# A change to a kernel

A Trainium2 kernel in raw Bass. Each change is traced through the code before it is run; then its result is given, and at the end why.

## The inputs

From the reference program:

~~~python
D_MODEL = 1024
BATCH = 1
SEQ = 256
DEPTH = 2
N_EVEN = (DEPTH + 1) // 2
N_ODD = DEPTH // 2
N_Q_HEADS = 8
N_KV_HEADS = 2
HEAD_DIM = 64
Q_GROUP = N_Q_HEADS // N_KV_HEADS
WINDOW = 128
ATTN_BLOCK = 128
ALIBI_MAX = 8.0
CONV_WIDTH_B = D_MODEL // 2
CONV_GROUPS_B = 8
CONV_K_B = 3
Q_DIM = N_Q_HEADS * HEAD_DIM
KV_DIM = N_KV_HEADS * HEAD_DIM
EVEN_IN = Q_DIM + 2 * KV_DIM + 3 * CONV_WIDTH_B
EVEN_MIX = Q_DIM + CONV_WIDTH_B
EVEN_SPLITS = (Q_DIM, Q_DIM + KV_DIM, Q_DIM + 2 * KV_DIM, Q_DIM + 2 * KV_DIM + CONV_WIDTH_B, Q_DIM + 2 * KV_DIM + 2 * CONV_WIDTH_B)
LRU_WIDTH = D_MODEL
LRU_HEADS = 8
LRU_HEAD_DIM = LRU_WIDTH // LRU_HEADS
CONV_K_C = 4
LRU_C = 8.0
D_FF = (D_MODEL * 7) // 2
N_EXPERTS = 8
TOP_K = 2
MOE_BLOCK = 128
NORM_EPS = 1e-6
NEG_INF = -1e30
ROPE_THETA = 10000.0
Q_BLOCK = 128
BIG = 1e9
NSA_HEADS = 8
NSA_KV_GROUPS = 2
NSA_HEADS_PER_GROUP = NSA_HEADS // NSA_KV_GROUPS
CMP_BLOCK = 32
CMP_STRIDE = 16
CMP_HIDDEN = 256
SLC_BLOCK = 64
SLC_TOPK = 16
def setup_inputs(seed=0):
    out = dict(first_inputs(seed))
    for name, value in second_inputs(seed + 1).items():
        if name != "x":
            out[name + "_2"] = value
    return out
def setup_inputs(seed=0):
    import zlib
    import numpy as np
    out = dict(_drawn_inputs(seed))
    spreads = {}
    factors = {'hy_q_gain': 6.118,
     'hy_k_gain': 2.854,
     'rg_gate_a_b': 50.456,
     'rg_gate_x_b': 28.748,
     'cmp_pos_k_2': 32.298,
     'cmp_pos_v_2': 3.238,
     'diff_lk1_2': 5.555,
     'diff_lk2_2': 8.0,
     'sgu_norm_2': 7.964,
     'b_merge_2': 8.0,
     'hy_sinks': 8.0,
     'diff_subln_2': 2.954}
    for name, (base, spread) in spreads.items():
        noise = np.random.default_rng([zlib.crc32(name.encode()), seed]).standard_normal(out[name].shape)
        drawn = base * np.exp(spread * noise) if base else spread * noise
        out[name] = __import__('jax').numpy.asarray(drawn.astype(out[name].dtype))
    for name, factor in factors.items():
        out[name] = (out[name] * factor).astype(out[name].dtype)
    return out
~~~

## The kernel

This version passes the check below. Parts that the changes do not touch are left out, as marked.

~~~python
import math
from contextlib import ExitStack
import numpy as np
import concourse.bass as bass
from concourse import mybir
F32 = mybir.dt.float32
I32 = mybir.dt.int32
U32 = mybir.dt.uint32
ACT = mybir.ActivationFunctionType
ALU = mybir.AluOpType
AX = mybir.AxisListType
P = 128
D = 1024
KT = D // P
T = 256
# ... lines 16 to 19 left out
SLOTS = 6
SLOTW = 2048
COLS = 256
NEXP = 8
NCMP = 15
CAP = 96
STEPS_1 = 3584 // COLS
STEPS_2 = 2816 // COLS
MCOLS = 512
STEPS_M = 3584 // MCOLS
MOE_SLOTS = 6 * STEPS_M
# ... lines 31 to 74 left out
def fused_two_blocks(nc, ins, out):
    L2 = ins["w_in_2"].shape[0]
    JOB = job_starts(L2)
    SLOT = slot_starts(L2)
    with ExitStack() as ctx:
        def sb(name, shape, dt=F32):
            return ctx.enter_context(nc.sbuf_tensor(name, shape, dt))
        sems = {}
        def sem(name):
            if name not in sems:
                sems[name] = ctx.enter_context(nc.semaphore(name))
            return sems[name]
# ... lines 87 to 91 left out
        TT = sb("heads_feat", [P, 6144])
        SG = sb("merge_gates", [P, 6144])
        GT = sb("gelu_tmp", [P, 2048])
        SC = sb("scores", [P, 2, 4, T])
# ... lines 96 to 119 left out
        ps = ctx.enter_context(nc.psum_tensor("ps", [P, 8, 512], F32))
# ... lines 121 to 124 left out
        hcur = TT[:, 2048:2048 + KT * CAP].rearrange("p (k c) -> p k c", k=KT)
        gcur = TT[:, 3072:3072 + T]
        ycur = TT[:, 4096:4096 + D]
        yfeat = TT[:, 5120:5120 + KT * CAP].rearrange("p (d c) -> p d c", d=KT)
# ... lines 129 to 138 left out
        HBS = SC[:, 1, :, :].rearrange("p a b -> p (a b)")[:, 0:4 * CAP].rearrange("p (f c) -> p f c", f=4)
# ... lines 140 to 144 left out
        THS = GT[:, 0:4 * CAP]
        AAS = GT[:, 1024:1024 + 4 * CAP]
# ... lines 147 to 208 left out
        for base, rows in ((0, rows_a), (P, rows_b)):
            r = base
            for name, n in rows:
# ... lines 212 to 247 left out
        def fill_slot(l, c):
            first = FILL["blocks"]
            return SLOT[f"fill_a{l}"] + c if c < first else SLOT[f"fill_b{l}"] + c - first
        def w_slot(q):
            return ring[:, q % SLOTS, :]
        def chunk(w, c0, n=COLS):
            return w.rearrange("(k p) n -> p k n", p=P)[:, :, bass.ds(c0, n)]
        def load_rows(engine, tile, base, rows, name):
            for n, count in rows:
# ... lines 257 to 262 left out
        def _(sp):
            def load(q, src, shape=None, ecount=None):
                if ecount is not None or q >= SLOTS:
                    sp.wait_ge(sem("slots_used"), q - SLOTS + 1 + (0 if ecount is None else ecount))
                dst = w_slot(q)
                if shape is not None:
                    dst = dst.rearrange("p (k n) -> p k n", k=shape)
                sp.dma_start(dst, src).then_inc(sem(f"slot_in{q % SLOTS}"), 16)
            def columns(name, w, starts):
                for i, c0 in enumerate(starts):
                    load(SLOT[name] + i, chunk(w, c0), KT)
            def up(w, e, s):
                if e is None:
                    return chunk(w, s * COLS)
                return w[bass.ds(e * KT, KT), :, bass.ds(s * COLS, COLS)].rearrange("k p n -> p k n")
            def down(w, e, s, steps):
                r = (s if e is None else e * steps + s) * COLS
                return w[bass.ds(r, COLS), :].rearrange("(f p) n -> p f n", p=P)
            def experts(wg, wu, wd):
                q0 = SLOT["moe"]
                def columns_of(w, e, s, j):
                    return w[bass.ds(e * KT + 4 * j, 4), :, bass.ds(s * MCOLS, MCOLS)].rearrange("k p n -> p k n")
                def rows_of(e, s, j):
# ... lines 286 to 305 stand in the diff
                    ec = 0
                    def step(s, b, x):
                        load(b, up(wg, e, s), KT, x)
                        load(b + 1, up(wu, e, s), KT, x)
                        load(b + 2, down(wd, e, s - 1, steps), 2, x)
                    load(q0, up(wg, e, 0), KT, ec)
                    load(q0 + 1, up(wu, e, 0), KT, ec)
                    with sp.Fori(0, (steps - 1) // 2) as i:
                        for j in range(2):
                            step(i * 2 + 1 + j, q0 + 2 + 3 * j, ec + i * 6)
                    if (steps - 1) % 2:
                        step(steps - 1, q0 + 3 * (steps - 1) - 1, ec)
                    load(q0 + 3 * steps - 1, down(wd, e, steps - 1, steps), 2, ec)
                expert(None)
            def overflow(wg, wu, wd, steps):
                def put(q, src, k, extra, wait):
                    if wait:
                        sp.wait_ge(sem("slots_used_over"), q - SLOTS + 1 + extra)
                    sp.dma_start(w_slot(q).rearrange("p (k n) -> p k n", k=k), src).then_inc(
                        sem(f"slot_in_over{q % SLOTS}"), 16)
                sp.wait_ge(sem("slots_used"), SLOT["in0"])
                with sp.Fori(0, NEXP) as e:
                    sp.wait_ge(sem("ffn_out_over"), e + 1)
                    ec = e * (3 * steps)
                    put(0, up(wg, e, 0), KT, ec, False)
                    put(1, up(wu, e, 0), KT, ec, False)
                    def step(s, b, x):
                        put(b, up(wg, e, s), KT, x, b >= SLOTS)
                        put(b + 1, up(wu, e, s), KT, x, b + 1 >= SLOTS)
                        put(b + 2, down(wd, e, s - 1, steps), 2, x, b + 2 >= SLOTS)
                    step(1, 2, ec)
                    step(2, 5, ec)
                    with sp.Fori(0, (steps - 3) // 2) as i:
                        for j in range(2):
                            step(i * 2 + 3 + j, 8 + 3 * j, ec + i * 6)
                    for s in range(3 + (steps - 3) // 2 * 2, steps):
                        step(s, 3 * s - 1, ec)
                    put(3 * steps - 1, down(wd, e, steps - 1, steps), 2, ec, True)
                sp.wait_ge(sem("slots_used_over"), 3 * steps * NEXP)
            for t in range(TT_):
                sp.dma_start(X[:, t, :], ins["x"][0, t * P:(t + 1) * P, :]).then_inc(sem("x_in"), 16)
            load_rows(sp, col_a, 0, rows_a, "params_a_in")
# ... lines 348 to 350 left out
            sp.wait_ge(sem("slots_used"), SLOT["ffn0"] + 1)
            for a, n in enumerate(("rg_gate_a_w", "rg_gate_x_w")):
                sp.dma_start(RGW[:, a, :, :], ins[n][0].rearrange("h i j -> i h j")).then_inc(sem("rg_gates_in"), 16)
# ... lines 354 to 356 left out
            moe = (ins["moe_w_gate"][0].rearrange("e (k p) n -> (e k) p n", p=P),
                   ins["moe_w_up"][0].rearrange("e (k p) n -> (e k) p n", p=P),
                   ins["moe_w_down"][0].rearrange("e f n -> (e f) n"), STEPS_1)
            experts(*moe[:3])
            sp.wait_ge(sem("overflow_known"), 1)
            with sp.If(sp.value_load(over_i[0:1, 0:1], min_val=0, max_val=1) > 0):
                overflow(*moe)
            for l in range(L2):
                columns(f"in{l}", ins["w_in_2"][l], [COLS * c for c in range(5)] + [1304 + COLS * c for c in range(6)])
                def fills(cs):
                    for c in cs:
                        load(fill_slot(l, c), chunk(ins["w_in_2"][l], 1304 + COLS * (6 + c)) if c < N_Z else
                             chunk(ins["w_merge_2"][l], COLS * (c - N_Z)), KT)
                fills(range(FILL["blocks"]))
                for i, w in enumerate((ins["cmp_k_w1_2"][l], ins["cmp_v_w1_2"][l])):
                    for h in range(2):
                        load(SLOT[f"cmp{l}"] + 2 * i + h, chunk(w[h * D:(h + 1) * D, :], 0), KT)
                fills(range(FILL["blocks"], N_Z + 12))
                for n, i in enumerate(BRANCH_ORDER):
                    w = ins[("w_branch_a_2", "w_branch_b_2", "w_branch_c_2")[i]][l]
                    for h in range(2):
                        load(SLOT[f"branch{l}"] + 2 * n + h, chunk(w, 512 * h, 512), 4)
                columns(f"out{l}", ins["w_out_2"][l], [COLS * c for c in range(4)])
                ffn(f"ffn{1 + l}", ins["w_ffn1_2"][l], ins["w_ffn3_2"][l], ins["w_ffn2_2"][l], STEPS_2)
            for t in range(TT_):
                sp.wait_ge(sem("y_ready"), t + 1)
                sp.dma_start(out[0, t * P:(t + 1) * P, :], XN[:, t, :]).then_inc(sem("y_out"), 16)
            sp.wait_ge(sem("y_out"), 16 * TT_)
        @block.gpsimd
        def _(pool):
# ... lines 387 to 400 left out
            def rows():
                for l in range(L2):
                    v, sub = lrow(l)
                    for i, n in enumerate(("diff_lq1_2", "diff_lk1_2", "diff_lq2_2", "diff_lk2_2")):
                        row(v[:, i, :], ins[n][l], "rows_in")
                    row(sub, ins["diff_subln_2"][l], "rows_in")
                pool.dma_start(router_w[:, :, :], ins["moe_router"][0].rearrange("(k p) n -> p k n", p=P)).then_inc(
                    sem("rows_in"), 16)
                pool.dma_start(posi[:, :], ins["positions_2"].rearrange("o (t p) -> p (o t)", p=P),
                               allow_slow_non_contiguous=True).then_inc(sem("rows_in"), 16)
            powers, halves = [0], [0]
            def moe_consts():
                pool.wait_ge(sem("rg_z_ready"), 8)
                make(pool.iota(iotac, pattern=[[1, CAP]], base=0, channel_multiplier=0,
# ... lines 415 to 419 left out
            def power(out_, in_, name):
# ... lines 421 to 423 left out
                pool.tensor_tensor(out_, in_, mhalf[:, 0:in_.free_size()] if len(shape) == 2 else
# ... lines 425 to 454 left out
            def turn(name):
                if name == "norm":
                    t = halves[0] % 2
                    power(rstd[:, t:t + 1], ms[:, t:t + 1], name)
                    halves[0] += 1
                elif name == "hy_heads":
                    power(hrs, hms, name)
                else:
                    power(vrs, vms, name)
# ... lines 464 to 474 left out
        def _(pe):
            n_act, n_dve, n_slot = [0], [0], [0]
            def act_job(emit, slot_job=False):
# ... lines 478 to 480 left out
                emit(ps[:, n % 2, :]).then_inc(sem("slots_used" if slot_job else "act_full"), 1)
                n_act[0] += 1
            def dve_job(emit, slot_job=False):
# ... lines 484 to 486 left out
                emit(ps[:, 2 + n % 2, :]).then_inc(sem("slots_used" if slot_job else "dve_full"), 1)
                n_dve[0] += 1
            def slot():
                q = n_slot[0]
                pe.wait_ge(sem(f"slot_in{q % SLOTS}"), 16 * (q // SLOTS + 1))
# ... lines 492 to 552 left out
            def start_stage(i, half):
                h, n = h_of(i), n_act[0]
                banks = [ps[:, (n + j) % 2, :] for j in range(2)]
# ... lines 556 to 558 left out
                half(h, w[0], banks[0], 0, True)
# ... lines 560 to 562 left out
                half(h, w[1], banks[1], 0, False)
                half(h, w[0], banks[0], 1, True).then_inc(sem("slots_used"), 1)
                half(h, w[1], banks[1], 1, False).then_inc(sem("slots_used"), 1)
                n_act[0] += 2
            def out_stage(lhs):
                ws = []
                for t in range(TT_):
                    for c in range(4):
                        if t == 0:
                            ws.append(slot().rearrange("p (k n) -> p k n", k=KT))
                        for k in range(KT):
                            mm = pe.matmul(ps[:, 4 + 2 * t + c // 2, (c % 2) * COLS:(c % 2 + 1) * COLS],
                                           lhs(k, t, c == 0), ws[c][:, k, :], start=(k == 0), stop=(k == KT - 1))
                        if t == 1:
                            mm.then_inc(sem("slots_used"), 1)
                        elif c == 3:
                            mm.then_inc(sem("y_first_full"), 1)
            steps_done, experts_done = [0], [0]
            def landed(q, rounds, over=""):
                pe.wait_ge(sem(f"slot_in{over}{q % SLOTS}"), rounds * 16 + 16 * (q // SLOTS + 1))
                return w_slot(q)
            def gate_up(q, s, rounds, wait, rhs=hT, n=T, over=""):
                for b in range(2):
                    w = landed(q + b, rounds, over).rearrange("p (k n) -> p k n", k=KT)
                    if b == 0 and wait is not None:
                        pe.wait_ge(sem("hidden_ready" + over), wait)
                    bank = ps[:, 2 * (s % 2) + b, :]
# ... lines 590 to 593 left out
                    mm.then_inc(sem("slots_used" + over), 1)
            def down(q, s, rounds, ready, start, stop, over=""):
                w = landed(q, rounds, over).rearrange("p (f n) -> p f n", f=2)
                pe.wait_ge(sem("hidden_ready" + over), ready)
                for f in range(2):
                    for t in range(TT_):
                        for h in range(2):
                            mm = pe.matmul(ps[:, 4 + 2 * t + h, :], HB[:, s % 2, f, t * P:(t + 1) * P],
                                           w[:, f, h * 512:(h + 1) * 512],
                                           start=(start and f == 0), stop=(stop and f == 1))
                mm.then_inc(sem("slots_used" + over), 1)
            def down_last(q, s):
                qs = (q, q + 1)
                w = []
                for t in range(TT_):
                    for j in range(2):
                        if t == 0:
                            w.append(landed(qs[j], 0).rearrange("p (f n) -> p f n", f=2))
                            pe.wait_ge(sem("hidden_ready"), steps_done[0] + s + j + 1)
                        for f in range(2):
                            for h in range(2):
                                mm = pe.matmul(ps[:, 4 + 2 * t + h, :], HB[:, (s + j) % 2, f, t * P:(t + 1) * P],
                                               w[j][:, f, h * 512:(h + 1) * 512], start=False, stop=(j == 1 and f == 1))
                        if t == 1:
                            mm.then_inc(sem("slots_used"), 1)
                        elif j == 1:
                            mm.then_inc(sem("y_first_full"), 1)
            def ffn(name, steps, after):
                q0 = SLOT[name]
                assert q0 == n_slot[0]
                a0, y0 = steps_done[0], experts_done[0]
# ... lines 625 to 628 left out
                feature_half(h, w[0], ps[:, 0, :], 0, True)
                norm(after, 1)
                w.append(landed(q0 + 1, 0).rearrange("p (k n) -> p k n", k=KT))
                feature_half(h, w[1], ps[:, 1, :], 0, False)
                for b in range(2):
                    feature_half(h, w[b], ps[:, b, :], 1, b == 0).then_inc(sem("slots_used"), 1)
                gate_up(q0 + 2, 1, 0, a0 if a0 else None)
                if y0:
                    pe.wait_ge(sem("ffn_out"), y0)
                down(q0 + 4, 0, 0, a0 + 1, True, False)
                with pe.Fori(0, (steps - 3) // 2) as i:
                    for j in range(2):
                        s = 2 + j
                        gate_up(q0 + 3 * s - 1, s, i, a0 + s - 1 + i * 2)
                        down(q0 + 3 * s + 1, s - 1, i, a0 + s + i * 2, False, False)
                for s in range(2 + (steps - 3) // 2 * 2, steps):
                    gate_up(q0 + 3 * s - 1, s, 0, a0 + s - 1)
                    if s < steps - 1:
                        down(q0 + 3 * s + 1, s - 1, 0, a0 + s, False, False)
                down_last(q0 + 3 * steps - 2, steps - 2)
                n_slot[0] += 3 * steps
                steps_done[0] += steps
                experts_done[0] += 1
# ... lines 652 to 678 stand in the diff
                                    mm = pe.matmul(ps[c:c + 64, 4 + d // 4, (d % 4) * CAP:(d % 4 + 1) * CAP],
                                                   w[:, f, d * P + c:d * P + c + 64], HBS[:, 2 * j + f, :],
                                                   start=False, stop=(j == 1 and f == 1), skip_group_check=True)
# ... lines 682 to 688 stand in the diff
                def scatter(t, e):
# ... lines 690 to 721 stand in the diff
                with pe.Fori(0, NEXP) as e:
                    es, ea = e * (3 * steps // SLOTS), e * steps
                    pe.wait_ge(sem("ffn_out_over"), e + 1)
                    gate_up(0, 0, es, None, over=o)
                    gate_up(2, 1, es, None, over=o)
                    down(4, 0, es, ea + 1, True, False, o)
                    with pe.Fori(0, (steps - 2) // 2) as i:
                        for j in range(2):
                            s = 2 + j
                            x = ea + i * 2
                            gate_up(3 * s - 1, s, es + i, s - 1 + x, over=o)
                            down(3 * s + 1, s - 1, es + i, s + x, False, False, o)
                    down(3 * steps - 1, steps - 1, es, steps + ea, False, True, o)
            def ffn_drained():
                pe.wait_ge(sem("hidden_ready"), steps_done[0])
            units = [0]
            def attention(q_of, k_of, v_of, dv, kinds, between=None):
                u0 = units[0]
                todo = [(kd, t, g) for kd in range(kinds) for t in range(TT_) for g in range(2)]
                def scores(i):
                    kd, t, g = todo[i]
                    u = u0 + i
# ... lines 744 to 746 left out
                    for i_ in range(4):
                        h = HEAD_AT[4 * g + i_]
                        mm = pe.matmul(ps[:, 4 + 2 * (u % 2) + i_ // 2, (i_ % 2) * T:(i_ % 2) * T + nk],
# ... lines 750 to 753 left out
                if between is not None:
                    between(-1)
                for i, (kd, t, g) in enumerate(todo):
# ... lines 757 to 769 left out
                    if between is not None:
# ... lines 771 to 844 left out
            for half_ in range(2):
                pe.wait_ge(sem("selection_ready"), half_ + 1)
                for k in range(KT):
                    def gather(bank):
                        for t in range(TT_):
                            mm = pe.matmul(bank[:, 0:4 * CAP], XN[:, t, k * P:(k + 1) * P],
# ... lines 851 to 855 left out
            for e in range(NEXP):
                def turned(bank):
                    for t in range(TT_):
                        mm = pe.transpose(bank[0:CAP, t * P:(t + 1) * P], SELG[:, t, e, :], ident[:, :])
# ... lines 860 to 866 left out
            for l in range(L2):
# ... lines 868 to 894 left out
                def emit(bank):
                    for k in range(8):
                        for j in range(4):
# ... lines 898 to 900 left out
                            if k == 7 and j < 3:
                                mm.then_inc(sem("slots_used"), 1)
# ... lines 903 to 1009 left out
        def _(act):
            n_job = [0]
            n_full = [0]
            def drain(move, q=None):
                n = n_job[0]
                if q is None:
                    n_full[0] += 1
                    act.wait_ge(sem("act_full"), n_full[0])
                else:
                    act.wait_ge(sem("slots_used"), q + 1)
                move(ps[:, n % 2, :]).then_inc(sem("act_drained"), 1)
                n_job[0] += 1
            def copy(out_, in_):
                return act.activation(out_, in_, ACT.Copy)
# ... lines 1024 to 1028 left out
            def norm(first_sem, first, second_sem, second):
                act.wait_ge(sem(first_sem), first)
                sum_squares(0)
                act.wait_ge(sem("rstd_ready"), norm_powers[2 * norms[0]] + 1)
                act.activation(XN[:, 0, :], X[:, 0, :], ACT.Copy, scale=rstd[:, 0:1]).then_inc(sem("xn_ready"), 1)
                act.wait_ge(sem(second_sem), second)
                sum_squares(1)
                norms[0] += 1
            steps_done = [0]
            def step(s, q, ready, n=512, over=""):
                act.wait_ge(sem("slots_used" + over), q + 1)
                if ready is not None:
                    act.wait_ge(sem("gate_ready" + over), ready)
                act.activation(TH[:, s % 2, :], ps[:, 2 * (s % 2), 0:n], ACT.Tanh, scale=0.5).then_inc(
                    sem("tanh_ready" + over), 1)
            def ffn(name, steps):
                q0, a0 = SLOT[name], steps_done[0]
                step(0, q0, a0 - 1 if a0 else None)
                step(1, q0 + 2, a0 if a0 else None)
                with act.Fori(0, (steps - 2) // 2) as i:
                    for j in range(2):
                        s = 2 + j
                        step(s, q0 + 3 * s - 1 + i * 6, a0 + s - 1 + i * 2)
                for s in range(2 + (steps - 2) // 2 * 2, steps):
# ... lines 1053 to 1084 stand in the diff
                    es, ea = e * (3 * steps), e * steps
                    act.wait_ge(sem("ffn_out_over"), e + 1)
                    step(0, 0 + es, None, over=o)
                    step(1, 2 + es, None, over=o)
                    with act.Fori(0, (steps - 2) // 2) as i:
                        for j in range(2):
                            s = 2 + j
                            step(s, 3 * s - 1 + es + i * 6, s - 1 + ea + i * 2, over=o)
            units = [0]
            def attention(kinds, sinks=False, between=None):
                u0 = units[0]
                todo = [(kd, t, g) for kd in range(kinds) for t in range(TT_) for g in range(2)]
                def exps(i):
                    kd, t, g = todo[i]
                    u = u0 + i
                    nk = P * (t + 1)
                    act.wait_ge(sem("maxima_ready"), u + 1)
                    for h in range(4):
                        ins_ = act.activation(SC[:, u % 2, h, 0:nk], SC[:, u % 2, h, 0:nk], ACT.Exp,
                                              bias=nmx[:, u % 2, h:h + 1], accum_out=sm[:, u % 2, h:h + 1])
                    ins_.then_inc(sem("probs_ready"), 1)
                    if sinks:
                        act.activation(ske[:, u % 2, :], sks[:, u % 2, :], ACT.Exp).then_inc(sem("sinks_ready"), 1)
                exps(0)
                if between is not None:
                    between(-1)
                for i, (kd, t, g) in enumerate(todo):
# ... lines 1112 to 1118 left out
                    if between is not None:
# ... lines 1120 to 1124 left out
            def hy_in(i):
                c = HY_ORDER[i]
                if i < 3:
                    drain(lambda bank: copy(QKV[:, :, c * COLS:(c + 1) * COLS],
                                            bank.rearrange("p (t n) -> p t n", t=2)), SLOT["hy_in"] + i)
                else:
                    drain(lambda bank: copy(HYC[:, 2 * (c - 3):2 * (c - 3) + 2, :],
                                            bank.rearrange("p (m n) -> p m n", m=2)), SLOT["hy_in"] + i)
# ... lines 1133 to 1136 left out
            act.activation(HCOL[:, 0:na], COL[:, 0:na], ACT.Copy, scale=0.5).then_inc(sem("half_cols"), 1)
            act.activation(HCOL[:, P:P + nb], COL[:, P:P + nb], ACT.Copy, scale=0.5).then_inc(sem("half_cols"), 1)
# ... lines 1139 to 1149 left out
            def x_part(c):
                drain(lambda bank: copy(RX[:, 2 * c:2 * c + 2, 3:259], bank.rearrange("p (m n) -> p m n", m=2)),
                      SLOT["rg_x"] + c)
            def y_part(c):
                def move(bank):
                    copy(PJ[:, 512 * c:512 * c + 512], bank)
                    return act.activation(RG[:, 512 * c:512 * c + 512], bank, ACT.Square, scale=math.sqrt(0.044715))
                drain(move, SLOT["rg_y"] + c)
            def y_tanh(c):
                act.wait_ge(sem("rg_gelu_in"), c + 1)
                g = RG[:, 512 * c:512 * c + 512]
                act.activation(g, g, ACT.Tanh, scale=GELU_C).then_inc(sem("rg_gelu_tanh"), 1)
# ... lines 1162 to 1164 left out
            def gate_part(h):
                def gates_of(bank):
                    act.activation(TR[:, h, :], bank[:, 0:T], ACT.Tanh, scale=0.5, bias=half("rg_gate_a_b", h))
                    return act.activation(TI[:, h, :], bank[:, T:2 * T], ACT.Tanh, scale=0.5, bias=half("rg_gate_x_b", h))
# ... lines 1169 to 1172 left out
                act.activation(TA[:, h, :], TR[:, h, :], ACT.Exp, scale=n4sp[:, h:h + 1], bias=n4sp[:, h:h + 1])
                act.activation(SQ[:, h * T:(h + 1) * T], TR[:, h, :], ACT.Tanh, scale=sp4[:, h:h + 1],
# ... lines 1175 to 1188 left out
            for e in range(NEXP):
                drain(lambda bank: copy(GM[0:CAP, e * T:(e + 1) * T], bank[0:CAP, 0:T]))
            moe()
# ... lines 1192 to 1198 left out
            for l in range(L2):
                norm("x_first_ready" if l else "scatter_added", 3 + 2 * l if l else 2 * NEXP + 2, "ffn_out", 2 + l)
# ... lines 1201 to 1217 left out
                for c in range(11):
                    inputs(c, SLOT[f"in{l}"] + c)
                drain(lambda bank: act.activation(GA[:, :, :], bank[:, 0:48].rearrange("p (t n) -> p t n", t=2),
                                                  ACT.Tanh, scale=0.5))
                filled = [0]
                def fill(count):
                    for _ in range(count):
                        c = filled[0] - N_Z
                        def move(bank):
                            for m in range(2):
                                x = act.activation(SGv[:, 2 * c + m, :], bank[:, m * T:(m + 1) * T], ACT.Tanh,
                                                   scale=0.5, bias=half("b_merge_2", 24 * l + 2 * c + m))
                            return x
                        if c < 0:
                            def z_part(bank, i=filled[0]):
                                z = bank.rearrange("p (t n) -> p t n", t=2)
                                copy(PJ2[:, :, 2816 + COLS * i:2816 + COLS * (i + 1)], z)
                                return act.activation(GZ[:, :, COLS * i:COLS * (i + 1)], z, ACT.Square,
                                                      scale=math.sqrt(0.044715))
# ... lines 1237 to 1247 left out
                drain(lambda bank: copy(CR, bank[:, 0:COLS]), SLOT[f"cmp{l}"] + 3)
                def hidden(bank):
# ... lines 1250 to 1253 left out
                drain(hidden)
                act.wait_ge(sem("cmp_gelu_in"), l + 1)
                act.activation(GT[:, 256:376], GT[:, 256:376], ACT.Tanh, scale=GELU_C).then_inc(sem("cmp_gelu_tanh"), 1)
# ... lines 1257 to 1268 left out
                act.activation(GZ, GZ, ACT.Tanh, scale=GELU_C).then_inc(sem("sgu_gelu_tanh"), 1)
# ... lines 1270 to 1297 left out
        def _(dve):
# ... lines 1299 to 1305 left out
            def drain(move, q=None, extra=None):
                n = n_job[0]
                if q is None:
                    n_full[0] += 1
                    dve.wait_ge(sem("dve_full"), n_full[0])
                else:
                    dve.wait_ge(sem("slots_used"), q + 1)
                if extra is not None:
                    extra(ps[:, 2 + n % 2, :])
                move(ps[:, 2 + n % 2, :]).then_inc(sem("dve_drained"), 1)
                n_job[0] += 1
            norms, powers = [0], [0]
            def tt(o, a, b, op):
                return dve.tensor_tensor(o, a, b, op)
            def stt(o, a, s, b, op0, op1):
                return dve.scalar_tensor_tensor(out=o, in0=a, scalar=s, in1=b, op0=op0, op1=op1)
            def power(out_, sums, n, name, eps=EPS):
                dve.tensor_scalar(out_, sums, 1.0 / n, eps, ALU.mult, ALU.add).then_inc(sem("ms_ready"), 1)
# ... lines 1324 to 1330 left out
            def norm(gain, second=None):
# ... lines 1332 to 1337 left out
                if second is not None:
# ... lines 1339 to 1348 left out
            def y_half(t, scale):
                return stt(X[:, t, :], ps[:, 4 + 2 * t:6 + 2 * t, :].rearrange("p a b -> p (a b)"), scale, X[:, t, :],
                           ALU.mult, ALU.add)
            def first_half(scale):
                firsts[0] += 1
                dve.wait_ge(sem("y_first_full"), firsts[0])
                y_half(0, scale).then_inc(sem("x_first_ready"), 1)
            def out_stage(scale, name, gain):
                first_half(scale)
                def second():
                    dve.wait_ge(sem("slots_used"), SLOT[name] + 4)
                    y_half(1, scale).then_inc(sem("out_added"), 1)
                norm(gain, second)
            steps_done, outs_done = [0], [0]
            def step(s, q, done, n=512, over=""):
                p = s % 2
                dve.wait_ge(sem("tanh_ready" + over), done + 1)
                stt(AA[:, p, :], TH[:, p, :], 1.0, ps[:, 2 * p, 0:n], ALU.add, ALU.mult).then_inc(
                    sem("gate_ready" + over), 1)
                dve.wait_ge(sem("gate_ready" + over), done + 1)
                dve.wait_ge(sem("slots_used" + over), q + 2)
                h = HB[:, p, :, :].rearrange("p f t -> p (f t)")
                tt(h, AA[:, p, :], ps[:, 2 * p + 1, 0:n], ALU.mult).then_inc(sem("hidden_ready" + over), 1)
            def flush(gate, name, done):
                for t in range(TT_):
                    r = y_half(t, gate(t))
                r.then_inc(sem(name), 1)
                dve.wait_ge(sem(name), done)
            def ffn(name, steps):
                q0, a0 = SLOT[name], steps_done[0]
                step(0, q0, a0)
                step(1, q0 + 2, a0 + 1)
                with dve.Fori(0, (steps - 2) // 2) as i:
                    for j in range(2):
                        s = 2 + j
                        step(s, q0 + 3 * s - 1 + i * 6, a0 + s + i * 2)
                for s in range(2 + (steps - 2) // 2 * 2, steps):
                    step(s, q0 + 3 * s - 1, a0 + s)
                steps_done[0] += steps
                outs_done[0] += 1
                first_half(0.5)
                def second():
                    dve.wait_ge(sem("slots_used"), q0 + 3 * steps)
# ... lines 1392 to 1425 stand in the diff
                dve.wait_ge(sem("scatter_added"), 2 * NEXP + 2)
            def overflow(steps):
                o = "_over"
                dve.tensor_scalar(rank, rank, float(CAP), None, ALU.is_ge).then_inc(sem("beyond_cap"), 1)
                dve.wait_ge(sem("beyond_cap"), 1)
                tt(gates[:, :, :], gates[:, :, :], rank, ALU.mult).then_inc(sem("ffn_out_over"), 1)
                dve.wait_ge(sem("ffn_out_over"), 1)
                with dve.Fori(0, NEXP) as e:
                    es, ea = e * (3 * steps), e * steps
                    step(0, 0 + es, 0 + ea, over=o)
                    step(1, 2 + es, 1 + ea, over=o)
                    with dve.Fori(0, (steps - 2) // 2) as i:
                        for j in range(2):
                            s = 2 + j
                            step(s, 3 * s - 1 + es + i * 6, s + ea + i * 2, over=o)
                    dve.wait_ge(sem("slots_used_over"), 3 * steps + es)
                    flush(lambda t: gates[:, t, bass.ds(e, 1)], "ffn_out_over", e + 2)
            units = [0]
            def attention(kinds, mask_of, finish, sinks=False):
                u0 = units[0]
                todo = [(kd, t, g) for kd in range(kinds) for t in range(TT_) for g in range(2)]
                def masked(i):
# ... lines 1448 to 1455 left out
                    stt(s, ps[:, 4 + 2 * b:6 + 2 * b, :].rearrange("p a (c n) -> p (a c) n", c=2)[:, :, 0:nk],
# ... lines 1457 to 1509 left out
            for n in range(4):
# ... lines 1511 to 1513 left out
                for k in (1, 2):
                    link(stt(o, HYX[:, n, k:k + 256], COL[:, w + 4 * k + n:w + 4 * k + n + 1], o, ALU.mult, ALU.add))
# ... lines 1516 to 1524 left out
            def angles():
# ... lines 1526 to 1539 left out
                for c in (c1, c2, c3):
                    link(stt(ang, turns, -c, ang, ALU.mult, ALU.add))
# ... lines 1542 to 1564 left out
            link(stt(p_, p_, 2.0, s2_, ALU.mult, ALU.add))
# ... lines 1566 to 1580 left out
            def gelu_of(i):
                y, g = PJ[:, i * 512:(i + 1) * 512], RG[:, i * 512:(i + 1) * 512]
                dve.wait_ge(sem("act_drained"), JOB["rg_mix"] + RG_ORDER.index(f"y{i}") + 1)
                stt(g, g, 1.0, y, ALU.add, ALU.mult).then_inc(sem("rg_gelu_in"), 1)
# ... lines 1585 to 1641 left out
            dve.tensor_scalar(over_i[:, :], over_f, float(CAP), None, ALU.is_gt).then_inc(sem("overflow_known"), 1)
# ... lines 1643 to 1672 left out
            for l in range(L2):
# ... lines 1674 to 1730 left out
                dve.wait_ge(sem("act_drained"), JOB[f"hidden{l}_end"])
# ... lines 1732 to 1757 left out
                stt(GZ, GZ, 1.0, z, ALU.add, ALU.mult).then_inc(sem("sgu_gelu_in"), 1)
# ... lines 1759 to 1767 left out
                stt(z, GZ, 1.0, z, ALU.add, ALU.mult).then_inc(sem("sgu_z_ready"), 1)
# ... lines 1769 to 1777 left out
                for t in range(TT_):
                    stt(v[:, t, :], v[:, t, :], vrs[:, t, 0:1], sgn_row, ALU.mult, ALU.mult).then_inc(
# ... lines 1780 to 1820 left out
                for n, i in enumerate(BRANCH_ORDER):
# ... lines 1822 to 1825 left out
                    for c in range(4):
# ... lines 1827 to 1829 left out
                        drain(lambda bank: stt(tmp, g, 1.0, bank.rearrange("p (m t) -> p m t", m=2), ALU.add, ALU.mult),
# ... lines 1831 to 1838 left out
            for t in range(TT_):
# ... lines 1840 to 1843 left out
                stt(XN[:, t, :], X[:, t, :], rstd[:, t:t + 1], SG[:, 0:D], ALU.mult, ALU.mult).then_inc(sem("y_ready"), 1)
# ... lines 1845 to 1869 left out
~~~

## The check

Each version is built for the chip and then run in the instruction-level simulator with its race detector on. The run must end, and the outputs must be finite and agree with the reference within bounds. A version can fail by a data race, a semaphore race, a deadlock, NaN or inf, wrong values, a read of memory that it has not written, or a refusal by the build. The simulator fills memory that was never written with NaN and refuses most reads of bytes that still belong to an earlier tile.

## Change 1, to the kernel above

~~~diff
--- before.py
+++ after.py
@@ -286,20 +286,14 @@
                     return wd[bass.ds((e * (2 * STEPS_M) + s * 2 + j) * COLS, COLS), :].rearrange("(f p) n -> p f n", p=P)
                 with sp.Fori(0, NEXP) as e:
                     ec = e * MOE_SLOTS
-                    for j in range(2):
-                        load(q0 + j, columns_of(wg, e, 0, j), 4, ec)
-                    for j in range(2):
-                        load(q0 + 2 + j, columns_of(wu, e, 0, j), 4, ec)
-                    with sp.Fori(0, STEPS_M - 1) as i:
+                    with sp.Fori(0, STEPS_M) as i:
                         x = ec + i * 6
                         for j in range(2):
-                            load(q0 + 4 + j, columns_of(wg, e, i + 1, j), 4, x)
+                            load(q0 + j, columns_of(wg, e, i, j), 4, x)
                         for j in range(2):
-                            load(q0 + 6 + j, rows_of(e, i, j), 2, x)
+                            load(q0 + 2 + j, columns_of(wu, e, i, j), 4, x)
                         for j in range(2):
-                            load(q0 + 8 + j, columns_of(wu, e, i + 1, j), 4, x)
-                    for j in range(2):
-                        load(q0 + MOE_SLOTS - 2 + j, rows_of(e, STEPS_M - 1, j), 2, ec)
+                            load(q0 + 4 + j, rows_of(e, i, j), 2, x)
             def ffn(name, wg, wu, wd, steps):
                 q0 = SLOT[name]
                 def expert(e):
@@ -652,27 +646,30 @@
             def moe():
                 q0 = SLOT["moe"]
                 assert q0 == n_slot[0]
-                a0 = steps_done[0]
                 pe.wait_ge(sem("act_drained"), n_act[0])
                 pe.wait_ge(sem("dve_drained"), n_dve[0])
-                def columns_by_tokens(q, bank, rounds, name, wait):
+                def columns_by_tokens(q, banks, rounds, e):
                     for j in range(2):
                         w = landed(q + j, rounds).rearrange("p (k n) -> p k n", k=4)
-                        if j == 0:
-                            pe.wait_ge(sem(name), wait)
+                        if j == 0 and len(banks) == 1:
+                            pe.wait_ge(sem("gate_sums_read"), rounds + 1)
+                        elif j == 0:
+                            pe.wait_ge(sem("scatter_added"), e * 2 + 1)
+                        each = 4 // len(banks)
                         for m in range(4):
+                            out_ = ps[:, banks[m // each], m % each * CAP:(m % each + 1) * CAP]
                             for k in range(4):
                                 for c in (0, 64):
-                                    mm = pe.matmul(ps[c:c + 64, bank, m * CAP:(m + 1) * CAP],
-                                                   w[:, k, m * P + c:m * P + c + 64], hcur[:, 4 * j + k, :],
-                                                   start=(j == 0 and m == 0 and k == 0), stop=(j == 1 and k == 3),
-                                                   skip_group_check=True)
+                                    mm = pe.matmul(out_[c:c + 64], w[:, k, m * P + c:m * P + c + 64],
+                                                   hcur[:, 4 * j + k, :], start=(j == 0 and m % each == 0 and k == 0),
+                                                   stop=(j == 1 and k == 3), skip_group_check=True)
+                            if len(banks) == 2 and j == 1 and m == 1:
+                                mm.then_inc(sem("up_half_full"), 1)
                         mm.then_inc(sem("slots_used"), 1)
-                def down_wide(q, rounds, ready):
+                def down_wide(q, rounds):
                     for j in range(2):
                         w = landed(q + j, rounds).rearrange("p (f n) -> p f n", f=2)
-                        if j == 0:
-                            pe.wait_ge(sem("hidden_ready"), ready)
+                        pe.wait_ge(sem("expert_hidden"), rounds * 2 + 2 + j)
                         for f in range(2):
                             for d in range(KT):
                                 for c in (0, 64):
@@ -682,7 +679,7 @@
                         mm.then_inc(sem("slots_used"), 1)
                 def turn(e):
                     pe.wait_ge(sem("expert_out_copied"), e + 1)
-                    pe.wait_ge(sem("scatter_added"), e * 2 + 1)
+                    pe.wait_ge(sem("scatter_added"), e * 2 + 2)
                     for d in range(KT):
                         mm = pe.transpose(ps[0:CAP, 6 + d // 4, (d % 4) * P:(d % 4 + 1) * P], yfeat[:, d, :], ident[:, :])
                     mm.then_inc(sem("expert_out_turned"), 1)
@@ -690,32 +687,27 @@
                     if t == 0:
                         pe.wait_ge(sem("expert_rows_copied"), e + 1)
                         pe.wait_ge(sem("gate_matrix_ready"), e + 1)
-                    elif e is not NEXP:
-                        pe.wait_ge(sem("scatter_added"), e * 2 + 2)
-                    b = 4 if t == 1 and e is NEXP else 6
+                        pe.wait_ge(sem("scatter_added"), e * 2 + 1)
                     for h in range(2):
-                        mm = pe.matmul(ps[:, b + h, :], gcur[0:CAP, t * P:(t + 1) * P],
+                        mm = pe.matmul(ps[:, (6, 2)[t] + h, :], gcur[0:CAP, t * P:(t + 1) * P],
                                        ycur[0:CAP, h * 512:(h + 1) * 512], start=True, stop=True)
                     mm.then_inc(sem("scatter_full"), 1)
+                pe.wait_ge(sem("tokens_ready"), 1)
+                pe.wait_ge(sem("expert_sums_clear"), 1)
                 with pe.Fori(0, NEXP) as e:
-                    es, done = e * (MOE_SLOTS // SLOTS), a0 + e * STEPS_M
-                    pe.wait_ge(sem("tokens_ready"), e + 1)
-                    columns_by_tokens(q0, 0, es, "gate_ready", done)
+                    with pe.Fori(0, STEPS_M) as i:
+                        n = e * STEPS_M + i
+                        columns_by_tokens(q0, (0,), n, e)
+                        columns_by_tokens(q0 + 2, (1, 2), n, e)
+                        down_wide(q0 + 4, n)
+                    scatter(0, e)
+                    scatter(1, e)
+                    pe.wait_ge(sem("tokens_ready"), e + 2)
+                    pe.wait_ge(sem("expert_sums_clear"), e + 2)
                     turn(e)
-                    columns_by_tokens(q0 + 2, 2, es, "hidden_ready", done)
-                    pe.wait_ge(sem("expert_sums_clear"), e + 1)
-                    scatter(0, e)
-                    with pe.Fori(0, STEPS_M - 1) as i:
-                        columns_by_tokens(q0 + 4, 0, es + i, "gate_ready", done + 1 + i)
-                        down_wide(q0 + 6, es + i, done + 1 + i)
-                        columns_by_tokens(q0 + 8, 2, es + i, "hidden_ready", done + 1 + i)
-                    scatter(1, e)
-                    down_wide(q0 + MOE_SLOTS - 2, es, done + STEPS_M)
-                turn(NEXP)
                 scatter(0, NEXP)
                 scatter(1, NEXP)
                 n_slot[0] += MOE_SLOTS * NEXP
-                steps_done[0] += STEPS_M * NEXP
                 experts_done[0] += 1
             def overflow(steps):
                 o = "_over"
@@ -1053,32 +1045,25 @@
                     step(s, q0 + 3 * s - 1, a0 + s - 1)
                 steps_done[0] += steps
             def moe():
-                q0, a0 = SLOT["moe"], steps_done[0]
-                def rows(e):
+                q0 = SLOT["moe"]
+                def clear_sums():
+                    act.memzero(ps[:, 4:6, 0:4 * CAP]).then_inc(sem("expert_sums_clear"), 1)
+                act.memzero(ycur).then_inc(sem("expert_rows_copied"), 1)
+                clear_sums()
+                with act.Fori(0, NEXP) as e:
+                    with act.Fori(0, STEPS_M) as i:
+                        n = e * STEPS_M + i
+                        act.wait_ge(sem("slots_used"), q0 + 2 + n * 6)
+                        act.wait_ge(sem("gate_sums_read"), n + 1)
+                        act.activation(THS, ps[:, 0, 0:4 * CAP], ACT.Tanh, scale=0.5).then_inc(sem("gate_tanh"), 1)
+                    act.wait_ge(sem("slots_used"), q0 + MOE_SLOTS + e * MOE_SLOTS)
+                    act.activation(yfeat, ps[:, 4:6, 0:4 * CAP].rearrange("p a (d c) -> p a d c", d=4),
+                                   ACT.Copy).then_inc(sem("expert_out_copied"), 1)
+                    act.wait_ge(sem("expert_out_copied"), e + 1)
+                    clear_sums()
                     act.wait_ge(sem("expert_out_turned"), e + 1)
                     act.activation(ycur[0:CAP, :], ps[0:CAP, 6:8, :].rearrange("p a b -> p (a b)"),
                                    ACT.Copy).then_inc(sem("expert_rows_copied"), 1)
-                def tanh(used, done):
-                    act.wait_ge(sem("slots_used"), used)
-                    act.wait_ge(sem("gate_ready"), done)
-                    act.activation(THS, ps[:, 0, 0:4 * CAP], ACT.Tanh, scale=0.5).then_inc(sem("tanh_ready"), 1)
-                def clear_sums():
-                    act.memzero(ps[:, 4:6, 0:4 * CAP]).then_inc(sem("expert_sums_clear"), 1)
-                act.memzero(yfeat).then_inc(sem("expert_out_copied"), 1)
-                clear_sums()
-                with act.Fori(0, NEXP) as e:
-                    es, done = e * MOE_SLOTS, a0 + e * STEPS_M
-                    tanh(q0 + 2 + es, done)
-                    rows(e)
-                    with act.Fori(0, STEPS_M - 1) as i:
-                        tanh(q0 + 6 + es + i * 6, done + 1 + i)
-                    act.wait_ge(sem("slots_used"), q0 + MOE_SLOTS + es)
-                    act.activation(yfeat, ps[:, 4:6, 0:4 * CAP].rearrange("p a (d c) -> p a d c", d=4),
-                                   ACT.Copy).then_inc(sem("expert_out_copied"), 1)
-                    act.wait_ge(sem("expert_out_copied"), e + 2)
-                    clear_sums()
-                rows(NEXP)
-                steps_done[0] += STEPS_M * NEXP
             def overflow(steps):
                 o = "_over"
                 with act.Fori(0, NEXP) as e:
@@ -1392,34 +1377,44 @@
                     y_half(1, 0.5).then_inc(sem("ffn_out"), 1)
                 return second
             def moe():
-                q0, a0 = SLOT["moe"], steps_done[0]
+                q0 = SLOT["moe"]
                 dve.memset(gcur[0:CAP, :], 0.0).then_inc(sem("gate_matrix_ready"), 1)
+                for name in ("scatter_added", "gate_sums_read", "expert_hidden"):
+                    dve.engine_nop().then_inc(sem(name), 1)
+                hidden = HBS.rearrange("p f c -> p (f c)")
                 def added(t, e):
                     dve.wait_ge(sem("scatter_full"), e * 2 + t + 1)
-                    b = 4 if t == 1 and e is NEXP else 6
-                    y = ps[:, b:b + 2, :].rearrange("p a b -> p (a b)")
+                    y = ps[:, (6, 2)[t]:(8, 4)[t], :].rearrange("p a b -> p (a b)")
                     return tt(X[:, t, :], X[:, t, :], y, ALU.add)
-                dve.engine_nop().then_inc(sem("scatter_added"), 1)
-                with dve.Fori(0, NEXP) as e:
-                    es, done = e * MOE_SLOTS, a0 + e * STEPS_M
-                    def wide(used, done):
-                        dve.wait_ge(sem("tanh_ready"), done + 1)
-                        dve.wait_ge(sem("hidden_ready"), done)
-                        stt(AAS, THS, 1.0, ps[:, 0, 0:4 * CAP], ALU.add, ALU.mult).then_inc(sem("gate_ready"), 1)
-                        dve.wait_ge(sem("gate_ready"), done + 1)
-                        dve.wait_ge(sem("slots_used"), used)
-                        tt(HBS.rearrange("p f c -> p (f c)"), AAS, ps[:, 2, 0:4 * CAP], ALU.mult).then_inc(
-                            sem("hidden_ready"), 1)
+                def tokens(e):
                     dve.tensor_copy(hcur.rearrange("p k c -> p (k c)"), HG[:, bass.ds(e * (KT * CAP), KT * CAP)]).then_inc(
                         sem("tokens_ready"), 1)
-                    wide(q0 + 4 + es, done)
+                def steps(e):
+                    with dve.Fori(0, STEPS_M) as i:
+                        n = e * STEPS_M + i
+                        dve.wait_ge(sem("gate_tanh"), n + 1)
+                        dve.wait_ge(sem("expert_hidden"), n * 2 + 1)
+                        stt(AAS, THS, 1.0, ps[:, 0, 0:4 * CAP], ALU.add, ALU.mult).then_inc(sem("gate_sums_read"), 1)
+                        dve.wait_ge(sem("gate_sums_read"), n + 2)
+                        dve.wait_ge(sem("up_half_full"), n + 1)
+                        tt(hidden[:, 0:2 * CAP], AAS[:, 0:2 * CAP], ps[:, 1, 0:2 * CAP], ALU.mult).then_inc(
+                            sem("expert_hidden"), 1)
+                        dve.wait_ge(sem("slots_used"), q0 + 4 + n * 6)
+                        tt(hidden[:, 2 * CAP:4 * CAP], AAS[:, 2 * CAP:4 * CAP], ps[:, 2, 0:2 * CAP],
+                           ALU.mult).then_inc(sem("expert_hidden"), 1)
+                def collect(e):
                     added(0, e).then_inc(sem("scatter_added"), 1)
-                    with dve.Fori(0, STEPS_M - 1) as i:
-                        wide(q0 + 10 + es + i * 6, done + 1 + i)
                     added(1, e).then_inc(sem("scatter_added"), 1)
                     dve.tensor_copy(gcur[0:CAP, :], GM[0:CAP, bass.ds(e * T, T)]).then_inc(sem("gate_matrix_ready"), 1)
+                tokens(0)
+                with dve.Fori(0, NEXP - 1) as e:
+                    steps(e)
+                    tokens(e + 1)
+                    collect(e)
+                steps(NEXP - 1)
+                dve.engine_nop().then_inc(sem("tokens_ready"), 1)
+                collect(NEXP - 1)
                 added(0, NEXP).then_inc(sem("scatter_added"), 1)
-                steps_done[0] += STEPS_M * NEXP
                 outs_done[0] += 1
                 added(1, NEXP).then_inc(sem("ffn_out"), 1)
                 dve.wait_ge(sem("ffn_out"), outs_done[0])
~~~

### Trace

1. The hunks in order.
- SP `experts`: one loop of STEPS_M trips, six loads: wg at q0, q0+1, wu at q0+2, q0+3, wd at q0+4, q0+5.
- PE `columns_by_tokens`: gate into bank 0, up into banks 1 and 2. New semaphores `gate_sums_read`, `up_half_full`. `down_wide` waits on `expert_hidden` per j.
- PE `turn` waits `scatter_added` at e*2+2.
- PE `scatter`: t=0 to banks 6,7, t=1 to banks 2,3. New loop order; the `steps_done` increment is dropped.
- ACT `moe`: zeroes `ycur` instead of `yfeat`; new `gate_tanh`; increment dropped.
- DVE `moe`: three seeding nops, the product split in two halves, `tokens`, `steps`, `collect`; increment dropped.

2. Ring counts. STEPS_M = 3584/512 = 7, MOE_SLOTS = 42, n = 7e+i runs 0..55. SP waits `slots_used` >= q-6+1+42e+6i, the release of the slot six loads earlier. PE `landed(q, n)` waits 16n + 16(q//6+1), one round per trip, since each trip fills each ring slot once. PE increments `slots_used` six times per trip, 336 = 42*8 in total. The counts agree.

3. `steps_done`. All three engines drop it, and MoE no longer raises `tanh_ready`, `gate_ready` or `hidden_ready`. The later `ffn` counts therefore stay consistent.

4. Bank 0. `gate_sums_read` is seeded to 1, and stt of step n raises it to n+2. PE gate n waits n+1, so stt n-1 has read bank 0. Tanh n-1 precedes that stt through `gate_tanh`. ACT waits `slots_used` >= q0+2+6n and `gate_sums_read` >= n+1, which covers both bank 0 and the reuse of THS. At n=55 the waits are 56, and the semaphore reaches 57. Closed.

5. AAS and HBS. `expert_hidden` is seeded to 1, and step n raises it to 2n+2 and 2n+3. stt n waits 2n+1, so both products of step n-1 have read AAS. `down_wide` j=0 waits 2n+2 and reads `HBS[:, 0:2]`; j=1 waits 2n+3 and reads `HBS[:, 2:4]`, matching the halves. Is HBS overwritten while down n-1 reads it? The first product waits `up_half_full` n+1, raised by a later matmul. The Trainium skill, "TensorE: Matmul & The Clock Gate", states that matmuls start and end in program order, so down n-1 is complete.

6. Banks 1 and 2 in the up stage. each = 2, so m=0,1 go to bank 1 and m=2,3 to bank 2, columns 0:96 and 96:192. `start` is true at j=0, k=0, m=0 and m=2, once per partition half c. The second column group finds its bits cleared and overwrites. `up_half_full` fires after the last bank-1 matmul (j=1, m=1), and `slots_used` sits on a different matmul (m=3). DVE reads bank 1 while PE writes bank 2. Up n+1 follows down n j=1, which waited 2n+3, so both reads are finished. Closed.

7. Banks 2,3 in scatter. `scatter_added` is seeded to 1; `collect(e)` raises it to 2e+2 and 2e+3. `scatter(1,e)` has no wait. Bank 2 was last read by the second product of step 7e+6, covered by the down wait 2n+3. The previous `added(1,e-1)` is covered by `scatter(0,e)` waiting 2e+1. Up of expert e waits 2e+1 before writing bank 2. For NEXP the wait is 17, reached by `collect(7)`. Closed.

8. Banks 6,7. `scatter(0,e)` waits `expert_rows_copied` e+1: the memzero for e=0, the row copy of expert e-1 otherwise, so ACT has finished reading. `turn(e)` waits 2e+2, the end of `added(0,e)`. The row copy waits `expert_out_turned` e+1, which follows scatter(1,e), so `ycur` is free. `added(0,e)` reads after `scatter_full` 2e+1. For e=0 zeros of `gcur` meet zeros of `ycur`, both written. Scatter e+1 pairs GM[e] with expert e's rows.

9. Banks 4,5 and `yfeat`. The copy waits `slots_used` >= q0+42(e+1). `expert_out_copied` now has no seed, so copy e gives e+1, matching `turn(e)` and the ACT wait before the clear. PE waits `expert_sums_clear` 1 first, then e+2, before the next expert's down. Copy e+1 overwrites `yfeat` after ACT waited `expert_out_turned` e+1. `yfeat` is written before its first read.

10. `gcur`. The copy in `collect(e)` follows `added(1,e)`, which waited `scatter_full` 2e+2, so PE has read `gcur`. The memset against the first copy is ordered through `gate_matrix_ready`, scatter(0,0) and `scatter_full`.

11. `hcur`. Is `tokens(e+1)` ordered after PE's reads? It follows a DVE wait `slots_used` >= q0+4+6n with n = 7e+6, the end of the last up stage. PE reads after `tokens_ready` e+2. At e=7 the nop gives 9. `tokens(0)` has no wait, as before the change; the lines before `moe` are left out.

12. X. `added(0,e)` and `added(0,e+1)` are ordered through `scatter_added` 2e+3 and `scatter_full`. The final total is 1+16+1 = 18 = 2*NEXP+2, which matches both printed waits.

13. Deadlock. At the end of an expert, PE scatter needs only trip e-1 products. DVE does `tokens`, then waits `scatter_full`. ACT copies, clears, then waits for the turn, which needs the copy and `added(0,e)`, both reachable. No cycle.

14. Ambiguous waits. DVE waits `expert_hidden` 2n+1 on its own counter, and the next raise comes after that wait. PE's wait for 2n+2 can see 2n+3 land unordered, but both raises come from one in-order engine queue and the threshold names one instruction. `tokens_ready`, `scatter_added` and `gate_sums_read` each have one incrementing engine. The nop on `tokens_ready` carries no data; PE reads no `hcur` after it. The seed of `expert_hidden` orders only the first AAS write, against left-out code, where `hidden_ready` a0 stood before; ffn0's products were waited on by PE long before.

15. Build. DVE `steps` has a `Fori` inside a `Fori`, plus one with Python e = 7. Register expressions such as n*2+2+j are of the kind used in `overflow`, where `es + i` and `x = ea + i * 2` appear. Each DVE instruction has one PSUM input. `act.memzero(ycur)` writes fp32 SBUF. Register pressure cannot be counted from the printed lines.

16. Weighing. No certain fault was found. The riskiest new access is PE writing bank 2 for up after the scatter into banks 2,3, closed by `pe.wait_ge(sem("scatter_added"), e * 2 + 1)`. Next is the unguarded `scatter(1, e)`, closed by the `expert_hidden` wait in `down_wide`. Residual risk lies in a same-engine ordering report or a build limit. The forecast is a pass.

Verdict before the run: it passes the check (chance of passing: 80 in 100).

### Result

The version passed the check. It also gave the right result on a Trainium2 chip.

## Why change 1 passed

A near version failed with a data race:

~~~text
PsumBankConflict: PSUM bank conflict (core 0): DVE READ(ps) and the earlier PE WRITE(ps) both use PSUM bank 1, partitions 0-31, and nothing orders them: the earlier instruction is PE instruction #1422 and engine DVE is only synchronized with PE instructions through #1411.
Prior Instruction I-2359 :  PE Matmult out=[dt.float32@ps_set+800:[[4096, 64], [1, 96]]] in=[dt.float32@heads_feat_set+2528:[[6144, 128], [1, 96]], dt.float32@weight_ring_set+9088:[[12288, 128], [1, 64]]] start_tensor_calc=False stop_tensor_calc=False tile_size=(128, 64) tile_position=(0, 0) 
[cut]
~~~

From that version to this one:

~~~diff
--- before.py
+++ after.py
@@ -649,17 +649,20 @@
                 pe.wait_ge(sem("act_drained"), n_act[0])
                 pe.wait_ge(sem("dve_drained"), n_dve[0])
-                def columns_by_tokens(q, bank, rounds):
+                def columns_by_tokens(q, banks, rounds, e):
                     for j in range(2):
                         w = landed(q + j, rounds).rearrange("p (k n) -> p k n", k=4)
-                        if bank == 0 and j == 0:
+                        if j == 0 and len(banks) == 1:
                             pe.wait_ge(sem("gate_sums_read"), rounds + 1)
+                        elif j == 0:
+                            pe.wait_ge(sem("scatter_added"), e * 2 + 1)
+                        each = 4 // len(banks)
                         for m in range(4):
+                            out_ = ps[:, banks[m // each], m % each * CAP:(m % each + 1) * CAP]
                             for k in range(4):
                                 for c in (0, 64):
-                                    mm = pe.matmul(ps[c:c + 64, bank, m * CAP:(m + 1) * CAP],
-                                                   w[:, k, m * P + c:m * P + c + 64], hcur[:, 4 * j + k, :],
-                                                   start=(j == 0 and m == 0 and k == 0), stop=(j == 1 and k == 3),
-                                                   skip_group_check=True)
-                            if bank == 1 and j == 1 and m == 1:
+                                    mm = pe.matmul(out_[c:c + 64], w[:, k, m * P + c:m * P + c + 64],
+                                                   hcur[:, 4 * j + k, :], start=(j == 0 and m % each == 0 and k == 0),
+                                                   stop=(j == 1 and k == 3), skip_group_check=True)
+                            if len(banks) == 2 and j == 1 and m == 1:
                                 mm.then_inc(sem("up_half_full"), 1)
                         mm.then_inc(sem("slots_used"), 1)
@@ -695,6 +698,6 @@
                     with pe.Fori(0, STEPS_M) as i:
                         n = e * STEPS_M + i
-                        columns_by_tokens(q0, 0, n)
-                        columns_by_tokens(q0 + 2, 1, n)
+                        columns_by_tokens(q0, (0,), n, e)
+                        columns_by_tokens(q0 + 2, (1, 2), n, e)
                         down_wide(q0 + 4, n)
                     scatter(0, e)
@@ -1398,5 +1401,5 @@
                             sem("expert_hidden"), 1)
                         dve.wait_ge(sem("slots_used"), q0 + 4 + n * 6)
-                        tt(hidden[:, 2 * CAP:4 * CAP], AAS[:, 2 * CAP:4 * CAP], ps[:, 1, 2 * CAP:4 * CAP],
+                        tt(hidden[:, 2 * CAP:4 * CAP], AAS[:, 2 * CAP:4 * CAP], ps[:, 2, 0:2 * CAP],
                            ALU.mult).then_inc(sem("expert_hidden"), 1)
                 def collect(e):
~~~

The weakest place is the early read of the up sums. DVE starts on `ps[:, 1, 0:2 * CAP]` as soon as `up_half_full` fires at `j == 1 and m == 1`, while PE still issues the matmuls for m = 2, 3. This holds because `each = 4 // len(banks)` with `(1, 2)` sends m = 2, 3 to bank 2. DVE reads `ps[:, 2, 0:2 * CAP]` only after `slots_used` reaches `q0 + 4 + n * 6`.

The near version kept all four groups in bank 1. Its message names a DVE read and a PE write on bank 1, partitions 0-31. The write's offset 800 is 512 + 288, so bank 1, column 3 × 96, group m = 3. The write's operands put it at j = 1, k = 1, c = 0, eleven matmuls after the one that raises `up_half_full`, and #1411 is eleven before #1422. The read is therefore the first product, on columns 0:192, which that write does not touch.

The deciding rule comes from the Trainium skill, "PSUM — Partial Sum Buffer": two engines on one bank and quadrant collide even at disjoint columns. The message agrees with it.

Bank 2 is also read by `added(1, e)`, so the split needed `pe.wait_ge(sem("scatter_added"), e * 2 + 1)`. A version with the split but without that wait was not run. Before the change, the single read of bank 2 waited on `slots_used` for the whole up stage.

The trace in hindsight. The forecast was right. Step 6 decided it: m = 2, 3 go to bank 2, so DVE reads bank 1 while PE writes bank 2. Step 7 closed the reuse of bank 2.

Step 14's claim of one incrementing engine stands: in the printed code DVE alone raises `tokens_ready`, `scatter_added` and `gate_sums_read`. Step 15's "Each DVE instruction has one PSUM input" is false as worded, since the memset and the copies into `hcur` and `gcur` read no PSUM; what matters is that none reads two. Step 13's "trip e-1" should read expert e-1. 

Steps 11 and 14 rested on left-out lines before `moe`, and step 15 could not count registers. The pass settles these for the build, the simulator and the one chip run. Step 16 named the scatter reuse as riskiest; the near version failed on the bank 1 overlap instead.

To carry over. When a change lets VectorE read part of a matmul result early on a mid-stage semaphore, check that the matmuls still to come write another PSUM bank or quadrant, not just other columns. Then check who last read any bank newly taken for the split.
